# A change to a kernel

A Trainium2 kernel in raw Bass. Each change is traced through the code before it is run; then its result is given, and at the end why.

## The inputs

From the reference program:

~~~python
D_MODEL = 1024
BATCH = 1
SEQ = 256
DEPTH = 2
HEAD_DIM = 64
A_HEADS = 4
IDX_HEADS = 8
IDX_DIM = 64
DSA_TOPK_MAX = 256
DSA_IDX_SCALE = (IDX_HEADS ** -0.5) * (IDX_DIM ** -0.5)
B_HEADS = 4
MOBA_BLOCK = 256
MOBA_TOPK = 3
MOBA_Q_CHUNK = 64
C_HEADS = 8
Q_BLOCK = 128
D_FF = 2816
ROPE_THETA = 10000.0
RMS_EPS = 1e-6
A_WIDTH = A_HEADS * HEAD_DIM
B_WIDTH = B_HEADS * HEAD_DIM
C_WIDTH = C_HEADS * HEAD_DIM
MIX_WIDTH = A_WIDTH + B_WIDTH + C_WIDTH
IN_SIZES = (A_WIDTH, HEAD_DIM, HEAD_DIM, IDX_HEADS * IDX_DIM, IDX_DIM, IDX_HEADS,
            B_WIDTH, B_WIDTH, B_WIDTH,
            C_WIDTH, C_WIDTH, C_WIDTH, C_HEADS, C_WIDTH)
IN_WIDTH = sum(IN_SIZES)
CTX_LEN = 256
GRID_W = 64
N_EVEN = (DEPTH + 1) // 2
N_ODD = DEPTH // 2
EPS = 1e-6
ML_HEADS = 4
ML_DQK = 128
ML_DV = 128
ML_CHUNK = 64
ML_QK_W = ML_HEADS * ML_DQK
ML_W = ML_HEADS * ML_DV
ML_GATES = 4 * ML_HEADS
GLA_HEADS = 4
GLA_DK = 64
GLA_DV = 128
GLA_LR = 16
GLA_TAU = 16.0
GLA_CHUNK = 32
RW_HEAD = 64
def setup_inputs(seed=0):
    out = dict(first_inputs(seed))
    for name, value in second_inputs(seed + 1).items():
        if name != "x":
            out[name + "_2"] = value
    return out
def setup_inputs(seed=0):
    import zlib
    import numpy as np
    out = dict(_drawn_inputs(seed))
    spreads = {}
    factors = {'a_q_norm': 5.354,
     'a_k_norm': 4.771,
     'b_q_norm': 5.813,
     'b_k_norm': 6.247,
     'c_q_norm': 5.351,
     'c_k_norm': 4.983,
     'norm_g_2': 3.111,
     'ffn_conv_b_2': 8.0,
     'ev_conv_b_2': 200.0,
     'ev_gla_b_2': 5.902,
     'ev_head_g_2': 113.06,
     'rw_w1_2': 176.774,
     'rw_w2_2': 172.854,
     'rw_a0_2': 5.859,
     'rw_a1_2': 5.848,
     'rw_a2_2': 5.867,
     'rw_w0_2': 3.816}
    for name, (base, spread) in spreads.items():
        noise = np.random.default_rng([zlib.crc32(name.encode()), seed]).standard_normal(out[name].shape)
        drawn = base * np.exp(spread * noise) if base else spread * noise
        out[name] = jnp.asarray(drawn.astype(out[name].dtype))
    for name, factor in factors.items():
        out[name] = (out[name] * factor).astype(out[name].dtype)
    return out
~~~

## The kernel

This version passes the check below. Parts that the changes do not touch are left out, as marked.

~~~python
from contextlib import ExitStack
from collections import namedtuple
import numpy as np
import concourse.bass as bass
from concourse import mybir
F32 = mybir.dt.float32
F32R = mybir.dt.float32r
ALU = mybir.AluOpType
ACT = mybir.ActivationFunctionType
AX = mybir.AxisListType
E05 = float(np.exp(np.float64(-0.5)))
WS = 2048
# ... lines 13 to 15 left out
WHIGH = RING + NSLOT * WS
XHIGH = WHIGH + HIGHS * WS
XLOW = XHIGH + 4096
ARENA = XLOW + 4096
# ... lines 20 to 42 left out
        self.eng, self.step, self.steps, self.before = eng, step, 0, None
# ... lines 44 to 55 left out
    def tt(self, o, a, b, op, then=None):
        self.turn()
        self.done(self.eng.tensor_tensor(o, a, b, op), then)
    def tsc(self, o, a, s1, s2, op0, op1, then=None):
# ... lines 60 to 64 left out
    def stt(self, o, a, s, b, op0, op1, then=None):
        self.turn()
        self.done(self.eng.scalar_tensor_tensor(out=o, in0=a, scalar=s, in1=b, op0=op0, op1=op1), then)
    def copy(self, o, i, then=None):
        self.turn()
        self.done(self.eng.tensor_copy(o, i), then)
    def red(self, o, i, op, then=None):
        self.turn()
        self.done(self.eng.tensor_reduce(o, i, AX.X, op), then)
    def peak(self, o, i, then=None):
        self.turn()
        self.done(self.eng.tensor_reduce(o, i, AX.X, ALU.max, negate=True), then)
    def recip(self, o, i, then=None):
        self.turn()
        self.done(self.eng.reciprocal(o, i), then)
    def fill(self, o, v, then=None):
        self.turn()
        self.done(self.eng.memset(o, v), then)
    def top8(self, o, i, then=None):
        self.turn()
        self.done(self.eng.max(o, i), then)
    def drop8(self, o, m8, i, v, then=None):
        self.turn()
        self.done(self.eng.match_replace(o, m8, i, v), then)
    def scan(self, o, a, b, init, op0, op1, then=None):
        self.turn()
        self.done(self.eng.tensor_tensor_scan(o, a, b, init, op0, op1), then)
class Scalar(Line):
    def act(self, o, i, f, then=None, bias=0.0, scale=1.0, total=None):
        self.turn()
        if total is None:
            self.done(self.eng.activation(o, i, f, bias=bias, scale=scale), then)
        else:
            self.done(self.eng.activation(o, i, f, bias=bias, scale=scale, accum_out=total), then)
    def copy(self, o, i, then=None, scale=1.0):
        self.turn()
        self.done(self.eng.activation(o, i, ACT.Copy, scale=scale), then)
class Pool(Line):
    def tt(self, o, a, b, op, then=None):
        self.turn()
        self.done(self.eng.tensor_tensor(o, a, b, op), then)
class Tensor:
    def __init__(self, eng):
        self.eng, self.taken = eng, [()] * 8
    def bank(self, b, *taken_by):
        for tick in self.taken[b]:
            self.eng.wait_ge(*tick)
        self.taken[b] = taken_by
# ... lines 113 to 116 left out
    def mm(self, o, l, r, a, z, then=None):
        ins = self.eng.matmul(o, l, r, start=a, stop=z)
        if then is not None:
            ins.then_inc(*then.of.next(then.key))
    def tr(self, o, i, ident, then=None):
        ins = self.eng.transpose(o, i, ident[0:i.shape[0], 0:i.shape[0]])
# ... lines 123 to 126 left out
def bm(ap, n):
    return ap.unsqueeze(1).to_broadcast([ap.shape[0], n, ap.shape[1]])
# ... lines 129 to 131 left out
def tile_plan(dr):
    plan = []
    def mod_tile(l, m):
        plan.append((("mod", l, m // 2, m % 2), dr["w_mod"][l, m // 2, m % 2], WS))
    def ffn_tiles(i, gu, dn, mod=None):
        for f in range(22):
            plan.append((("gu", i, f), gu[f], WS))
            n, part = mod_parts(f)
            if mod is not None and part < 2:
                mod_tile(mod, 2 * n + part)
        for n in range(2):
            for g in range(6):
                w = 512 * min(4, 22 - 4 * g)
                plan.append((("dn", i, n, g), dn[n, g][:, 0:w], w))
                if mod is not None and n == 0 and g < 2:
                    mod_tile(mod, 22 + g)
    for l in range(2):
        ffn_tiles(2 * l, dr["f1_gu"][l], dr["f1_dn"][l])
        for n in range(8):
            for g in range(2):
                w = 4 * (512 if n < 7 else 208)
                plan.append((("in", l, n, g), dr["w_in"][l, n, g][:, 0:w], w))
        for m in range(8 * l, 8 * l + 8):
            mod_tile(0, m)
        for g in (1, 0):
            for n in range(2):
                plan.append((("out", l, n, g), dr["w_out"][l, n, g], WS))
        ffn_tiles(2 * l + 1, dr["f2_gu"][l], dr["f2_dn"][l])
    for j in range(7):
# ... lines 161 to 172 stand in the diff
    for i in (1, 0, 2):
        for j in range(4):
            plan.append((("rkv", i, j), dr["rkvr"][i, j], WS))
            if i == 1:
                for name in ((), ("ra1", "rw1"), (), ("rg1", "ra2"))[j]:
                    plan.append(((name,), dr[name], APART[name]))
    plan.append((("rw2",), dr["rw2"], WS))
    plan.append((("rwo", 0, 0), dr["rwo"][0, 0], WS))
    plan.append((("rg2",), dr["rg2"], 1024))
    for n, g in ((0, 1), (1, 0), (1, 1)):
        plan.append((("rwo", n, g), dr["rwo"][n, g], WS))
    ffn_tiles(5, dr["fu"][1], dr["fd"][1])
    return plan
# ... lines 186 to 193 left out
SPLIT = ("gu", "dn", "in", "out", "evf", "evt", "evo")
# ... lines 195 to 197 left out
def split_runs(keys):
    runs = [[]]
    for key in keys:
        if key[0] in SPLIT:
            if key in RUNS:
                runs.append([])
            runs[-1].append(key)
    return runs
def program(nc, dr, out):
    ctx = ExitStack()
    with ctx:
# ... lines 209 to 212 left out
        def signal(name, keys):
            return Signal(sem(name), keys)
        def in_turn(name, *parts):
            whole = signal(name, [(part, key) for part, keys in parts for key in keys])
            return [Part(whole, part) for part, _ in parts]
        psum = ctx.enter_context(nc.psum_tensor("psum", [128, 8, 512], F32))
        def bank(i):
            return psum[:, i, :]
        cst = sb("cst", [128, CN])
        prm = sb("prm", [128, PN])
        cx = sb("cx", [128, CXN])
# ... lines 224 to 231 left out
        def at(name, shape, where, dt=F32):
            return nc.alloc_sbuf_tensor_at(name, shape, dt, offset=base + 4 * where)
        AN = SLAB - ARENA
        ring = at("ring", [128, NSLOT, WS], RING)
        ring_low = at("ring_low", [128, NSLOT, WS], RING, F32R)
        w_high = at("w_high", [128, HIGHS, WS], WHIGH, F32R)
# ... lines 238 to 241 left out
        arena = at("arena", [128, AN], ARENA)
        wide = at("wide", [128, SLAB - WHIGH], WHIGH)
        SMALL_AT = {"ra1": wide[:, 24576:25088], "rw1": wide[:, 32000:33024], "rg1": hc[:, 0, :], "ra2": hc[:, 1, :]}
        def C(name):
            o, w = COFF[name]
            if name in CA or name in CB:
                return cx[:, o:o + w]
            return cst[:, o:o + w]
        def P(name):
            o, w = POFF[name]
            return prm[:, o:o + w]
        ident = C("ident")
        s3 = P("cc").rearrange("p (w k) -> p w k", w=2)
        mD = modD[:, :].rearrange("p (c k w) -> p c k w", c=4, k=8)
        mT = [x[:, :].rearrange("p (c k w) -> p c k w", c=6, k=8) for x in modT]
        ng2 = P("ng2").rearrange("p (l i k) -> p l i k", l=2, i=4)
# ... lines 258 to 261 left out
        plan = tile_plan(dr)
        width = {key: w for key, _, w in plan}
        runs = split_runs([key for key, _, _ in plan])
# ... lines 265 to 270 left out
        freed = [key for key, _, _ in plan if key != ("rw1",)]
        freed.insert(freed.index(("rkv", 1, 2)) + 1, ("rw1",))
        w_free = signal("w_free", freed)
# ... lines 274 to 276 left out
        for key, _, _ in plan:
# ... lines 278 to 301 left out
        ld_cst, ld_prm, ld_cx, ld_x, ld_ctx = [sem("ld_" + n) for n in ("cst", "prm", "cx", "x", "ctx")]
        ld_gain = [sem(f"ld_gain{l}") for l in range(2)]
        ld_cxc, ld_cxb = sem("ld_cxc"), sem("ld_cxb")
# ... lines 305 to 322 left out
        def products(o, l, r, a, z):
            return [(o, l[0], r[0], a, False), (o, l[0], r[1], False, False), (o, l[1], r[0], False, z)]
        def mms(T, specs, then=None):
            for n, (o, l, r, a, z) in enumerate(specs):
                T.mm(o, l, r, a, z, then if n == len(specs) - 1 else None)
        def trs(T, specs, then=None):
            for n, (o, i) in enumerate(specs):
                T.tr(o, i, ident, then if n == len(specs) - 1 else None)
# ... lines 331 to 356 left out
        def src_of(q):
            if q[0] == "f":
                g = P("ng")[:, ((q[1] % 2) * 2 + q[1] // 2) * 8:((q[1] % 2) * 2 + q[1] // 2) * 8 + 8]
                return h, (lambda k: g[:, k:k + 1]), None, 0, 256
            if q[0] == "m":
                g = P("ng")[:, (4 + q[1]) * 8:(4 + q[1]) * 8 + 8]
                return h, (lambda k: g[:, k:k + 1]), None, 0, 256
            l = 0 if q in (("e", 0), ("e", 1), ("c", 4, 0), ("c", 4, 1)) else 1
            part, w = (1 if q[0] == "c" else 0), q[-1]
            both = q != ("c", 5, 0)
            return ((hc if w else h), (lambda k: mD[:, 2 * part, k, w:w + 1]),
                    (lambda k: mT[l][:, 3 * part, k, w:w + 1]), 256 if both and not w else 0, 512 if both else 256)
        def scratch_of(q):
            if q in RAW:
                o = 15616 + 256 * q[1]
                return arena[:, o:o + 256].rearrange("p (t j) -> p t j", t=2), arena[:, 16128:16640]
            else:
                o = 14108 if q[0] == "c" else 13312
                x = arena[:, o:o + 3072]
            d = x[:, 256:512] if q == ("c", 4, 0) else x[:, 0:256]
            return d.rearrange("p (t j) -> p t j", t=2), x[:, 2048:2560]
        def whole_of(q, k):
# ... lines 379 to 381 left out
            return arena[:, o:o + 256]
# ... lines 383 to 413 left out
        def norm_squares(A, q, n, ts=range(2)):
# ... lines 415 to 559 left out
        def norm_pe(T, q, ks=range(8)):
# ... lines 561 to 599 left out
        def half_products(T, k, cols, b, wt, o, then=None):
            x_hi, x_lo = xh(512), xl(512)
# ... lines 602 to 699 left out
        def ffn_pe(T, i):
# ... lines 701 to 709 left out
            x_hi, x_lo = xh(tok), xl(tok)
            def gate_up(f, ks):
                key = ("gu", i, f)
                te.wait_ge(*(w_lo[key] if is_split(key) else landed(key)))
                wt = (high(key), low(key)) if is_split(key) else ()
# ... lines 715 to 740 left out
            for f in range(2 if late or i == 4 else 0, 22):
                gate_up(f, range(8))
                if i == 4:
                    n, part = mod_parts(f)
# ... lines 745 to 813 left out
        def ffn_act(A, i):
# ... lines 815 to 822 left out
            for f in range(22 if i >= 4 else 0):
                bg = bank(2 * (f % 3))
# ... lines 825 to 1047 left out
        TWO = range(2)
# ... lines 1049 to 1058 left out
        sums = arena[:, 18208:18240].rearrange("p (b h) -> p b h", b=2)
# ... lines 1060 to 1112 left out
        def mod_pe(T, l, n, g):
            place, spad, _ = spare_of(l, n)
            b = mod_bank(l, n)
            key = ("mod", l, n, g)
            if g == 0:
                T.bank(b, mod_ok[l, n])
                T.eng.wait_ge(*spad_ok[place])
            T.eng.wait_ge(*landed(key))
            w = raw(key)
            for k in range(4):
                T.mm(bank(b)[32 * k:32 * k + 32, :], spad[:, 32 * (4 * g + k):32 * (4 * g + k) + 32],
                     w[:, 512 * k:512 * k + 512], g == 0, g == 1, w_free(key) if k == 3 else None)
        def mod_turn_pe(T, l, n):
            _, _, mrow = spare_of(l, n)
            T.eng.wait_ge(*mr_ok[l, n])
            for q in range(4):
                T.mm(bank(mod_bank(l, n))[:, 2 * q:2 * q + 2], mrow[:, 128 * q:128 * q + 128], pick, True, True,
                     mt_mm((l, n)) if q == 3 else None)
        def mod_act(A, l, n):
            A.eng.wait_ge(*w_free["mod", l, n, 1])
            before = MODS.index((l, n)) - 1
            if before >= 0:
                A.eng.wait_ge(*mt_mm[MODS[before]])
            A.copy(spare_of(l, n)[2], bank(mod_bank(l, n)), mr_ok((l, n)))
        def mod_dve(D, l, n):
            D.eng.wait_ge(*mt_mm[l, n])
            o = modT[l][:, :].rearrange("p (k w) -> p k w", w=2)
            bias = P("bm")[:, 48 * l:48 * l + 48]
            D.tt(o[:, 4 * n:4 * n + 4, :], bank(mod_bank(l, n))[:, 0:8].rearrange("p (k w) -> p k w", w=2),
                 bc(bias[:, 4 * n:4 * n + 4], 2), ALU.add, mod_ok((l, n)))
# ... lines 1143 to 1155 left out
        def mixer_pe(T, l):
            te = T.eng
            x_hi, x_lo = xh(256), xl(256)
            behind = behind_pe(T, l)
            for n in range(8):
                w = WIN[n]
                for g in TWO:
                    key = ("in", l, n, g)
                    te.wait_ge(*w_lo[key])
                    wt = high(key), low(key)
# ... lines 1166 to 1200 left out
            for g in (1, 0):
                for n in TWO:
                    key = ("out", l, n, g)
                    te.wait_ge(*w_lo[key])
                    wt = high(key), low(key)
# ... lines 1206 to 1440 left out
        def mixer_dve(D, l):
# ... lines 1442 to 1451 left out
            for s in range(20):
# ... lines 1453 to 1460 left out
                if step and step[1] == 2:
                    mod_dve(D, 0, step[0])
# ... lines 1463 to 1495 left out
        def behind_dve(D, l):
# ... lines 1497 to 1513 left out
            def rotated(tb):
# ... lines 1515 to 1517 left out
                for i in TWO:
                    D.tt(r4[:, :, i, :], x4[:, :, 1 - i, :], bm(sins[:, tb, i, :], 22), ALU.mult)
                x3 = x.rearrange("p (h d) -> p h d", d=32)
                D.tt(x3, x3, bm(C("cos")[:, 32 * tb:32 * tb + 32], 44), ALU.mult)
# ... lines 1522 to 1525 left out
            for stop in range(16):
# ... lines 1527 to 1540 left out
                elif stop == 11:
                    summed(1)
                    ve.wait_ge(*in_a[l, 4, 1])
                    D.tt(u, PP[:, :, CF0:CF0 + 8], bm(P("fb")[:, 8 * l:8 * l + 8], 2), ALU.add)
# ... lines 1545 to 1589 left out
        def gate_of(q):
# ... lines 1591 to 1593 left out
            if q[0] == "c":
                y, scr = CY[:, 0:2] if q[-1] or q[1] == 5 else CY[:, 2:4], arena[:, 15360:15872]
            elif q[0] == "e":
                y, scr = YO[:, 0:2] if q[-1] else YO[:, 2:4], arena[:, 10256:10768]
# ... lines 1598 to 1606 left out
        def gate_squares(A, q, n, js=range(2)):
            dst, y, col, w, scr, sm, b = gate_of(q)
            if n == 0 and (q[0], q[-1]) != ("e", 0):
                A.act(small[:, 216:217], ident[:, 0:1], ACT.Sqrt)
# ... lines 1611 to 1618 left out
        def gate_pe(T, q):
            dst, y, col, w, scr, sm, b = gate_of(q)
            T.eng.wait_ge(*md_ok[1 if q[0] == "r" or q[1] == 5 else 0, 1 if q[0] == "c" else 0])
            for n in TWO:
                T.bank(b + n, gd_ok[q, n])
                for k in range(4):
                    T.mm(bank(b + n)[:, 128 * k:128 * k + 128], mD[:, col, 4 * n + k, w:w + 1].to_broadcast([128, 128]),
                         ident, True, True, gb_mm((q, n)) if k == 3 else None)
        def gate_mult(D, q, n, js=TWO):
# ... lines 1628 to 1638 left out
        def gate_add(D, q, n, js=range(2)):
# ... lines 1640 to 1650 left out
        FOUR = range(4)
        QK = arena[:, 0:4096]
        MV = arena[:, 4096:6160].rearrange("p (b h v) -> p b h v", b=4, h=4)
        MOG = arena[:, 6160:10256].rearrange("p (b n) -> p b n", b=4)
        Y8 = arena[:, 10256:14352].rearrange("p (b n) -> p b n", b=4)
        GLR = arena[:, 13840:14352]
        GQ = arena[:, 14352:16400].rearrange("p (c t) -> p c t", c=4)
        GV = arena[:, 16400:18448].rearrange("p (b n) -> p b n", b=4)
        MG = arena[:, 18448:18512].rearrange("p (b n) -> p b n", b=4)
# ... lines 1660 to 1666 stand in the diff
            wide[:, 7168 + 512 * i:7680 + 512 * i] for i in range(13)]
        GEX, GQT, GKT, GAT = (GEXA, GEXB), (GQTA, GQTB), (GKTA, GKTB), (GATA, GATB)
        GSS = wide[:, 13824:14208]
        RB, RG = [[arena[:, 10256 + 1024 * j + 512 * i:10768 + 1024 * j + 512 * i] for i in TWO] for j in TWO]
        gc, em, dn = [arena[:, 18512 + 32 * i:18544 + 32 * i] for i in range(3)]
# ... lines 1672 to 1674 left out
        cw = P("cw").rearrange("p (j c) -> p j c", j=3)
        gw = C("gw").rearrange("p (z m j) -> p z m j", z=2, m=5)
        STRICT = (cx[:, 768:896], cx[:, 896:1024])
        ED = cx[:, 0:512]
        cmk = cx[:, 1024:1152].rearrange("p (z m j) -> p z m j", z=2, m=2)
        SUMS = small[:, 0:32].rearrange("p (b h) -> p b h", h=8)
        ORD = ({0: 0, 1: 1, 2: 2, 3: 3}, {1: 0, 0: 1, 3: 2, 2: 3})
        DIAG = (C("U"), C("L"))
        bl = small[:, 64:68]
        def unit_at(t, d):
            return [(t - d) // 7] if (t - d) % 7 == 0 and 0 <= (t - d) // 7 < 4 else []
        ef_mm = signal("ef_mm", range(6))
# ... lines 1687 to 1695 stand in the diff
        row_mm = signal("row_mm", [(0, "b"), (0, "g"), (0, "gc"), (1, "b"), (1, "g"), (0, "em"), (1, "gc"), (1, "em")])
        row_d = signal("row_d", [(0, "b"), (0, "g"), (0, "m"), (0, "gc"), (0, "bm"), (0, "neg"), (1, "b"), (1, "g"),
                                 (1, "m"), (1, "gc"), (1, "bm"), (1, "neg")])
        row_a = signal("row_a", TWO)
        STEPS = [(t // 4, t % 4) for t in range(32)]
        ml_mm = signal("ml_mm", [x for j, ph in STEPS for x in
                                 ([("bm", j)] if ph == 0 else [])
# ... lines 1703 to 1764 left out
        def ev_entry_pe(T):
# ... lines 1766 to 1784 left out
            for k in range(8):
                T.eng.wait_ge(*xl_ok[("e", 0), k])
                for c in range(4):
                    chunk(c, k, LAT)
                    if k == 7:
                        for n, part in mod_behind(c):
                            mod_pe(T, 0, n, part)
        def ev_pe(T):
            te = T.eng
            ev_entry_pe(T)
            x_hi, x_lo = xh(512), xl(512)
            for c in range(4, 13):
# ... lines 1797 to 1799 left out
                T.bank(c % 4, ef_d[c] if c < 8 else ef_a[c])
                for k in range(8):
                    o = 256 * k + 128 * (c % 2)
                    mms(T, products(bank(c % 4), [y[:, o:o + 128] for y in (high(key), low(key))],
                                    [x_hi[:, k, :], x_lo[:, k, :]], k == 0, k == 7),
                        None if k < 7 else w_free(key) if c % 2 or c == 12 else ef_mm(c // 2))
                for n, part in mod_behind(c):
                    if part < 2:
# ... lines 1808 to 1842 stand in the diff
            for n, tbs in ((1, (0, 1)), (1, (2, 3))):
                for g in TWO:
                    key = ("evo", n, g)
                    te.wait_ge(*w_lo[key])
                    wt = high(key), low(key)
                    for tb in tbs:
# ... lines 1849 to 1852 left out
                        for k in FOUR:
                            then = None
                            if k == 3:
                                then = w_free(key) if tb == 3 else eo_mm((n, tb)) if g else None
                            mms(T, products(bank(b), [y[:, 4 * g + k, c] for y in (x_hi, x_lo)],
                                            [y[:, 512 * k:512 * k + 512] for y in wt], g == 0 and k == 0,
                                            g == 1 and k == 3), then)
# ... lines 1860 to 1865 stand in the diff
                b = turn_bank(k)
                T.bank(b, yl_ok[k])
                T.eng.wait_ge(*yn_ok[k])
                trs(T, [(bank(b)[:, 128 * tb:128 * tb + 128], Y8[:, tb, 128 * k:128 * k + 128]) for tb in FOUR], yt_mm(k))
            turn(YORD[0])
            turn(YORD[1])
            for m, k in enumerate(YORD):
# ... lines 1873 to 1877 left out
                wt = high(key), low(key)
                for tb in FOUR:
# ... lines 1880 to 1886 left out
                    mms(T, products(bank(tb), [y[:, k, c] for y in (x_hi, x_lo)], [y[:, o:o + 512] for y in wt],
# ... lines 1888 to 1910 left out
        def mlstm_pe(T):
            te = T.eng
            for t in range(4):
                for z in [x for x in TWO if t == x]:
# ... lines 1915 to 1918 left out
                    for tb in FOUR:
                        ks = before_of(z, tb)
                        for n, kb in enumerate(ks):
                            T.mm(bank(5)[0:4, 128 * tb:128 * tb + 128], MG[:, kb, 8 * z + 4:8 * z + 8],
# ... lines 1923 to 1925 left out
                    for tb in FOUR:
                        T.mm(bank(6)[0:4, 128 * tb:128 * tb + 128], MG[:, tb, 8 * z:8 * z + 4], ident, True, True,
# ... lines 1928 to 1936 left out
            te.wait_ge(*et_a[0, 3])
            for j, ph in STEPS:
                if ph == 0:
# ... lines 1940 to 1943 left out
                    T.mm(bank(5), ident[0:4, hd:hd + 1].to_broadcast([4, 128]), RM[z][0:4, :], True, True, ml_mm(("bm", j)))
# ... lines 1945 to 1953 left out
        def gates_turned(T, z, what):
# ... lines 1955 to 1959 left out
            else:
                b = 6 if z else 5
                T.bank(b, row_a[z])
                te.wait_ge(*row_d[z, "bm"])
                src = RB[z]
            trs(T, [(bank(b)[:, 4 * tb:4 * tb + 4], src[0:4, 128 * tb:128 * tb + 128]) for tb in FOUR], row_mm((z, what)))
        def mlstm_act(A):
            se = A.eng
            for t in range(4):
                if t > 1:
                    z = t - 2
                    se.wait_ge(*row_mm[z, "em"])
                    A.act(em[:, 16 * z:16 * z + 16], bank(6 if z else 5)[:, 0:16], ACT.Exp, row_a(z), scale=-1.0)
                yield
            for j, ph in STEPS:
                if ph == 1:
# ... lines 1976 to 1979 left out
                    for kb, lo, hi in (((0, 128, 512), (1, 256, 512), (2, 384, 512)),
                                       ((1, 0, 128), (1, 256, 512), (0, 256, 512), (3, 256, 384)))[z]:
                        col = 16 * z + 4 * kb + hd
                        A.act(MPT[z][:, kb, lo:hi], bank(5)[:, lo:hi], ACT.Exp, ml_a(("off", j)) if kb == 2 + z else None,
                              bias=gc[:, col:col + 1])
                if ph == 2:
                    hd, z, kbs = stage_of(j)
                    se.wait_ge(*ml_d["e", j])
                    for kb in kbs:
                        col = 16 * z + 4 * kb + hd
                        A.act(MPT[z][:, kb, 128 * kb:128 * kb + 128], ED[:, 128 * kb:128 * kb + 128], ACT.Exp,
                              ml_a(("diag", j)) if kb == kbs[3] else None, bias=gc[:, col:col + 1])
                if (j, ph) == (7, 2):
                    A.act(small[:, 216:217], ident[:, 0:1], ACT.Sqrt)
# ... lines 1994 to 2007 left out
        def rows_in_act(A):
# ... lines 2009 to 2011 left out
            def rows(k):
                A.eng.wait_ge(*yt_mm[k])
                A.act(xh(512)[:, k, :], bank(turn_bank(k)), ACT.Identity, yh_ok(k), scale=P("hg2")[:, k:k + 1])
# ... lines 2015 to 2025 left out
        def mlstm_dve(D):
            ve = D.eng
            for t in range(4):
                for z in [x for x in TWO if t == x + 1]:
                    ve.wait_ge(*row_mm[z, "gc"])
                    D.copy(gc[:, 16 * z:16 * z + 16], bank(7)[:, 0:16], row_d((z, "gc")))
                    D.tt(RB[z][0:4, :], RB[z][0:4, :], RM[z][0:4, :], ALU.add, row_d((z, "bm")))
# ... lines 2033 to 2046 left out
            for j, ph in STEPS:
                if ph == 0:
                    ve.wait_ge(*ml_mm["bm", j])
                    if j:
                        ve.wait_ge(*ml_a["diag", j - 1])
                    D.stt(ED.rearrange("p (b t) -> p b t", b=4), bm(STRICT[j % 2], 4), -1e30,
# ... lines 2053 to 2140 left out
        def gla_pe(T):
            te = T.eng
            for t in TICKS:
                if t < 28:
# ... lines 2145 to 2148 left out
                    for c in FOUR:
                        T.mm(bank(0)[:, 128 * c:128 * c + 128], LA[:, c, 256 * z + 128 * hp:256 * z + 128 * hp + 128], w,
# ... lines 2151 to 2189 left out
        def scores(T, i):
# ... lines 2191 to 2199 left out
            elif kind == 4:
                for a in TWO:
                    T.bank(3 + a, gl_a["hi", u, a])
                    T.mm(bank(3 + a), ident[0:4, 8:9].to_broadcast([4, 128]), cst[0:4, 0:512], True, False)
# ... lines 2204 to 2233 left out
        def gla_act(A):
            se = A.eng
            for t in TICKS:
                for u in unit_at(t, 6):
# ... lines 2238 to 2240 left out
                    A.act(GEX[i % 2], GDX, ACT.Exp, gl_a(("ex", i)), scale=1.0 / 16)
                    A.act(GDX, GDX, ACT.Exp, gl_a(("ne", i)), scale=-1.0 / 16)
                if t < 28 and t % 7 != 5:
# ... lines 2244 to 2246 left out
                    A.act(GEX[t % 2], bank(0), ACT.Exp, gl_a(("ex", t)), scale=1.0 / 16)
# ... lines 2248 to 2363 left out
            y = Y8[:, :, 256 * u:256 * u + 256]
            D.tt(y, y, MOG[:, :, 256 * u:256 * u + 256], ALU.mult)
        def negated(D, i):
            x, a, b = log_parts(i)
            D.stt(a, x, -1.0, x, ALU.mult, ALU.min, lsn_d(i))
# ... lines 2369 to 2375 stand in the diff
                    small[:, 144 + 32 * z:160 + 32 * z].rearrange("p (b n) -> p b n", b=4))
        def ev_act(A):
            se = A.eng
            norm_act(A, ("e", 0))
            for c in range(13):
                se.wait_ge(*ef_done(c))
                p = bank(c % 4)
                if c < 8:
                    A.act(q4[:, c, :, :], p.rearrange("p (s t) -> p s t", s=2), ACT.Identity, ef_a(c),
                          scale=cw[:, 1, c:c + 1], bias=P("cb")[:, c:c + 1])
# ... lines 2386 to 2392 stand in the diff
                for n, part in mod_behind(c):
                    if part == 1:
# ... lines 2395 to 2405 stand in the diff
                    elif n == 1:
                        A.act(MOG[:, tb, 0:512], p, ACT.Sigmoid, then)
                    elif n == 2:
# ... lines 2409 to 2424 stand in the diff
            for g in (1, 0):
                split_on(split_act, A, ("evo", 0, g))
            for tb in (0, 2):
                se.wait_ge(*eo_mm[0, tb])
                A.copy(YO[:, tb, 0:512], bank(tb), eo_a((0, tb)))
# ... lines 2430 to 2442 left out
        def ev_dve(D):
# ... lines 2444 to 2447 left out
            for c in range(13):
                if c < 8:
                    x = bank(c % 4).rearrange("p (s t) -> p s t", s=2)
                    y = q4[:, c, :, :]
                    ve.wait_ge(*ef_a[c])
                    D.stt(y[:, :, 1:256], x[:, :, 0:255], cw[:, 0, c:c + 1], y[:, :, 1:256], ALU.mult, ALU.add)
                    D.stt(y[:, :, 0:255], x[:, :, 1:256], cw[:, 2, c:c + 1], y[:, :, 0:255], ALU.mult, ALU.add, ef_d(c))
                for n, part in mod_behind(c):
                    if part == 2:
                        mod_dve(D, 0, n)
                if c % 2 or c == 12:
# ... lines 2459 to 2486 stand in the diff
                split_on(split_dve, D, ("evo", 0, g))
            for tb in (1, 3):
                ve.wait_ge(*(w_free["evo", 0, 0] if tb == 3 else eo_mm[0, tb]))
                D.copy(YO[:, tb, 0:512], bank(tb), eo_d((0, tb)))
# ... lines 2491 to 2528 left out
        wv_high = parts_at("wv_high0", 29952, WS), parts_at("wv_high1", 6144, WS)
        HIGH_AT = {(1, 0): parts_at("wk_high0", 14336, WS), (1, 1): parts_at("wk_high1", 18432, WS)}
# ... lines 2531 to 2536 left out
        mu = P("mu").rearrange("p (i k) -> p i k", i=6)
        kv = P("kv").rearrange("p (i k) -> p i k", i=3)
# ... lines 2539 to 2548 left out
        lx = P("lnx").rearrange("p (i k) -> p i k", i=2)
# ... lines 2550 to 2671 left out
        def scan_pe(T, g):
# ... lines 2673 to 2703 left out
            def turn(o, x, then=None):
                for v in TWO:
                    T.tr(o[:, v], x[:, 2 * v:2 * v + 2, :].rearrange("p u t -> p (u t)"), ident, then if v else None)
# ... lines 2707 to 2712 left out
            def with_state(key, terms, l):
                part = (key[0], key[1] + "v")
                take(key)
                cross(False, rows(single(g, key)), terms, mm(part), True)
# ... lines 2717 to 3066 left out
        def lead(one, other, between=()):
# ... lines 3068 to 3113 left out
        def x_parts_high(A, i, cs=range(8)):
# ... lines 3115 to 3117 left out
        def x_parts_low(D, i, cs=range(8)):
# ... lines 3119 to 3121 left out
        def mix_block(D, i, to, c, then, lo=0):
# ... lines 3123 to 3462 left out
        def _(eng):
# ... lines 3464 to 3466 left out
            D.tt(pick, ident[:, 0:2], ident[:, 32:34], ALU.add)
            for i in (64, 96):
                D.tt(pick, pick, ident[:, i:i + 2], ALU.add)
# ... lines 3470 to 3482 left out
        def _(eng):
# ... lines 3484 to 3486 left out
            eng.dma_start(gn, dr["hg"][0]).then_inc(ld_gain[0], 16)
            eng.wait_ge(*rope_ok[0, 0, 1])
            eng.dma_start(gn, dr["hg"][1]).then_inc(ld_gain[1], 16)
            eng.wait_ge(*h_ok[("m", 1), 1, 1])
            eng.dma_start(cx[:, 0:1152], dr["cxc"]).then_inc(ld_cxc, 16)
            eng.wait_ge(*ml_a["diag", 7])
            eng.wait_ge(*gl_d["cm", 3])
            eng.dma_start(cx[:, 0:CXB], dr["cxb"]).then_inc(ld_cxb, 16)
            lead(scan_pool(G, 0), scan_pool(G, 1))
        @block.sync
        def _(eng):
            eng.dma_start(cst[:, :], dr["cst"]).then_inc(ld_cst, 16)
            eng.dma_start(h[:, :, :], dr["x"]).then_inc(ld_x, 16)
            eng.dma_start(prm[:, :], dr["prm"]).then_inc(ld_prm, 16)
            for key, src, w in plan:
                if key == ("gu", 0, 3):
                    eng.dma_start(cx[:, 0:CXA], dr["cxa"]).then_inc(ld_cx, 16)
                if key == ("gu", 0, 5):
                    eng.dma_start(hc[:, :, :], dr["ctx"]).then_inc(ld_ctx, 16)
# ... lines 3506 to 3520 left out
def constants():
# ... lines 3522 to 3524 left out
    out["ident"] = (i == j)
# ... lines 3526 to 3531 left out
    out["tri"] = -np.concatenate([0 * i + 0 * j, i <= j, 0 * i + 0 * j + 1], 1)
    out["cmask"] = np.concatenate([0.0 * (i + j), np.where(j <= i, 0.0, -1e30)], 1)
# ... lines 3534 to 3536 left out
    off, at = {}, 0
# ... lines 3538 to 3543 left out
def params(x):
    out = {}
    out["ng"] = cols(np.concatenate([x["ffn1_norm"], x["ffn2_norm"], x["mix_norm"]]))
# ... lines 3547 to 3550 left out
def tile_nk(w, widths, order=None):
    K, N = w.shape
    KC = K // 128
    G4 = (KC + 3) // 4
    out = np.zeros((len(widths), G4, 128, 2048), w.dtype)
    at = 0
    for n, wd in enumerate(widths):
        for g in range(G4):
            kc = min(4, KC - 4 * g)
            b = w[512 * g:512 * g + 128 * kc, at:at + wd].reshape(kc, 128, wd).transpose(1, 0, 2)
            out[n, g, :, 0:kc * wd] = b.reshape(128, kc * wd)
        at += wd
    return out
# ... lines 3564 to 3566 left out
def perm1():
    sizes = dict(aq=256, ak=64, av=64, iq=512, ik=64, iw=8, bq=256, bk=256, bv=256, cq=512, ck=512, cv=512, cf=8,
                 cg=512)
    at, pos = 0, {}
# ... lines 3571 to 3573 left out
    return np.concatenate([pos[k] for k in ("iq ik aq ak bq bk cq ck iw cf av bv cv cg").split()])
def layout(x):
    x = {k: np.asarray(v) for k, v in x.items()}
    a = {"cst": np.concatenate(list(CONST.values()), 1)}
    a["cxa"] = np.concatenate(list(CA.values()), 1)
    a["cxb"] = np.concatenate(list(CB.values()), 1)
    p = params(x)
    a["prm"] = np.concatenate(list(p.values()), 1)
    a["x"] = x["x"][0].reshape(2, 128, 1024).transpose(1, 0, 2)
    a["ctx"] = x["ctx_2"][0].reshape(2, 128, 1024).transpose(1, 0, 2)
    for n, s in (("f1", "ffn1"), ("f2", "ffn2")):
        a[n + "_gu"] = np.concatenate([np.stack([tile_col(x[s + "_w_gate"][l]) for l in range(2)]),
                                       np.stack([tile_col(x[s + "_w_up"][l]) for l in range(2)])], 3)
        a[n + "_dn"] = np.stack([tile_nk(x[s + "_w_down"][l], [512] * 2) for l in range(2)])
    pm = perm1()
    a["w_in"] = np.stack([tile_nk(x["w_in"][l][:, pm], [512] * 7 + [208]) for l in range(2)])
    a["w_out"] = np.stack([tile_nk(x["w_out"][l], [512] * 2) for l in range(2)])
    a["hg"] = np.stack([np.tile(np.concatenate(
# ... lines 3592 to 3594 left out
def kernel(**inputs):
# ... lines 3596 to 3601 left out
    arrays, dr = {}, {}
    for name, v in a.items():
        arrays["in_" + name] = v
        dr[name] = nc.dram_tensor("in_" + name, v.shape, mybir.dt.from_np(v.dtype), kind="ExternalInput").ap()
    out = nc.dram_tensor("out_0", (128, 2, 1024), F32, kind="ExternalOutput").ap()
    program(nc, dr, out)
# ... lines 3608 to 3610 left out
def level_sums(i, j):
    out = []
    for z in range(2):
        def to(ref):
            return (i <= ref if z == 0 else i >= ref).astype(np.float64)
        out.append(to(j) - to(j // 8 * 8 + 4))
        for m in (8, 16, 32, 64):
            d = to(j) - to(j // (2 * m) * 2 * m + (m if z else m - 1))
            out.append(np.where((j % (2 * m) >= m) == (z == 0), d, -d))
    return np.concatenate(out, 1)
def block_masks():
# ... lines 3622 to 3625 left out
    return np.concatenate([near, nextto] + back, 1)
def more_constants(out):
# ... lines 3628 to 3637 left out
    for name, parts in (("near", [near, near.T, near]), ("ms", [p < q, p > q]), ("mi", [p <= q, p >= q]),
                        ("joins", joins + [x.T for x in joins]), ("eye", [p == q])):
        out[name] = np.tile(np.concatenate(parts, 1), (2, 1))
# ... lines 3641 to 3643 left out
    out["tri2"] = -E05 * np.concatenate([a <= b, a < b, a >= b, a > b], 1)
def colsF(a):
    return a.reshape(-1, 22, 128).transpose(2, 0, 1).reshape(128, -1)
def more_params(out, x):
    out["ng2"] = cols(x["norm_g_2"])
    out["cc"] = cols(np.concatenate([x["c_2"].reshape(1, 1024), x["c_ctx_2"].reshape(1, 1024)]))
    out["bm"] = cols(x["b_mod_2"].reshape(-1, 1024))
    out["cw"] = cols(x["ev_conv_w_2"][0])
    out["cb"] = cols(x["ev_conv_b_2"])
    out["bg"] = np.tile(x["ev_b_gates_2"], (128, 1))
# ... lines 3654 to 3660 left out
def more_layout(a, x):
# ... lines 3662 to 3667 left out
    a["cxc"] = np.concatenate([np.tile(x["ev_gla_b_2"].reshape(1, 512), (128, 1)), w2p, i > j, i < j,
# ... lines 3669 to 3672 left out
    a["ra2"] = np.concatenate([x["rw_a2_2"][0], np.zeros((64, 1024), np.float32)])
# ... lines 3674 to 3678 left out
    a["rw2"] = np.concatenate([w2[0:64], w0[0:64], w0[64:128], w2[64:128]]).reshape(2, 128, 1024).transpose(1, 0, 2).reshape(128, 2048)
    a["rkvr"] = np.stack([tile_col(x["rw_w_rkv_2"][0, i], 256) for i in range(3)])
    a["rwo"] = tile_nk(x["rw_w_o_2"][0], [512] * 2)
    a["w_mod"] = np.stack([tile_nk(x["w_mod_2"][l], [512] * 12) for l in range(2)])
    wu = x["ffn_w_up_2"]
    a["fu"] = np.concatenate([np.stack([tile_col(wu[l][:, 0:2816]) for l in range(2)]),
                              np.stack([tile_col(wu[l][:, 2816:]) for l in range(2)])], 3)
    a["fd"] = np.stack([tile_nk(x["ffn_w_down_2"][l], [512] * 2) for l in range(2)])
    w = x["ev_w_in_2"][0]
    sizes = (("mq", 512), ("mk", 512), ("mv", 512), ("mo", 512), ("mg", 16), ("gq", 256), ("gk", 256), ("gv", 512),
             ("gg", 512), ("glr", 32))
    at, s = 0, {}
    for k, v in sizes:
        s[k] = w[:, at:at + v]
        at += v
    f = np.zeros((1024, 14 * 128), w.dtype)
# ... lines 3695 to 3702 stand in the diff
CB = {k: CONST.pop(k) for k in ("tri2", "near", "ms", "mi", "bones", "joins", "eye", "hs")}
COFF, CN = offsets(CONST)
COFFA, CXA = offsets(CA)
COFFB, CXB = offsets(CB)
COFF.update(COFFA)
COFF.update(COFFB)
CXN = max(CXA, CXB)
~~~

## The check

Each version is built for the chip and then run in the instruction-level simulator with its race detector on. The run must end, and the outputs must be finite and agree with the reference within bounds. A version can fail by a data race, a semaphore race, a deadlock, NaN or inf, wrong values, a read of memory that it has not written, or a refusal by the build. The simulator fills memory that was never written with NaN and refuses most reads of bytes that still belong to an earlier tile.

## Change 1, to the kernel above

~~~diff
--- before.py
+++ after.py
@@ -161,12 +161,11 @@
         plan.append((("evf", j), dr["evf"][j], WS))
         for m in {5: (21, 22), 6: (23,)}.get(j, (16 + j,)):
             mod_tile(0, m)
-    for n in range(5):
+    for n in range(4):
         for g in range(2):
-            w = 4 * (512 if n < 4 else 16)
-            plan.append((("evt", n, g), dr["evt"][n, g][:, 0:w], w))
-            if n < 4:
-                mod_tile(1, 2 * n + g)
+            plan.append((("evt", n, g), dr["evt"][n, g], WS))
+            for part in ((g,), (0, 1), ())[0 if n < 3 else 1 + g]:
+                mod_tile(1, 2 * n + part)
     for n, g in EVO:
         plan.append((("evo", n, g), dr["evo"][n, g], WS))
     ffn_tiles(4, dr["fu"][0], dr["fd"][0], 1)
@@ -1660,7 +1659,7 @@
         SLOTS = [high_of["evo", n, g] for n, g in EVO[0:3]]
         LA = wide[:, 2048 * SLOTS[0]:2048 * SLOTS[0] + 2048].rearrange("p (b n) -> p b n", b=4)
         MPF = [wide[:, 2048 * i:2048 * i + 2048] for i in SLOTS[1:]]
-        LS1, LS2 = [x.rearrange("p (b n) -> p b n", b=4) for x in MPF]
+        LS = [arena[:, 11024 + 1024 * z:12048 + 1024 * z].rearrange("p (b n) -> p b n", b=4) for z in TWO]
         MPT = [x.rearrange("p (k t) -> p k t", k=4) for x in MPF]
         RM = [wide[:, 6144 + 512 * i:6656 + 512 * i] for i in TWO]
         GEXA, GEXB, GDX, GQTA, GQTB, GKTA, GKTB, GKZ, GATA, GATB, GQB, GKBT, CMT = [
@@ -1687,9 +1686,9 @@
         ef_a = signal("ef_a", range(13))
         ef_d = signal("ef_d", range(8))
         es_ok = signal("es_ok", range(8))
-        et_mm = signal("et_mm", [(n, tb) for n in range(5) for tb in range(3)])
+        et_mm = signal("et_mm", ["gates"] + [(n, tb) for n in FOUR for tb in range(3)])
         et_a = signal("et_a", [(n, tb) for n in FOUR for tb in FOUR])
-        et_d = signal("et_d", FOUR)
+        et_d = signal("et_d", ["gates"])
         la_mm, la_ok = [signal(n, FOUR) for n in ("la_mm", "la_ok")]
         LOGS = (1, 2, 0, 3)
         lsn_d, lsn_a, lsn_ok = [signal(n, LOGS) for n in ("lsn_d", "lsn_a", "lsn_ok")]
@@ -1808,35 +1807,44 @@
                         mod_pe(T, 0, n, part)
                     else:
                         mod_turn_pe(T, 0, n)
-            for n in range(5):
-                w = 512 if n < 4 else 16
+            for n in FOUR:
+                if n == 3:
+                    te.wait_ge(ld_cxc, 16)
+                    for q in TWO:
+                        for z in TWO:
+                            b = 2 + 2 * q + z
+                            T.bank(b, la_ok[2 * q + z])
+                            for a in TWO:
+                                T.mm(bank(b)[:, 256 * a:256 * a + 256],
+                                     GLR[32 * z:32 * z + 16, 256 * q + 128 * a:256 * q + 128 * a + 128],
+                                     cx[:, 512:768][32 * z:32 * z + 16, :], True, True, la_mm(2 * q + z) if a else None)
                 for g in TWO:
                     key = ("evt", n, g)
                     te.wait_ge(*w_lo[key])
                     wt = high(key), low(key)
                     for tb in FOUR:
-                        b = (4 + 4 * n + tb) % 7
+                        b = row_bank(n, tb)
                         if g == 0:
-                            T.bank(b, et_a[n, tb] if n < 4 else et_d[tb])
+                            T.bank(b, et_a[n, tb])
                         c = slice(128 * tb, 128 * tb + 128)
                         for k in FOUR:
                             then = None
                             if k == 3:
                                 then = w_free(key) if tb == 3 else et_mm((n, tb)) if g else None
-                            mms(T, products(bank(b)[:, 0:w], [y[:, 4 * g + k, c] for y in (x_hi, x_lo)],
-                                            [y[:, w * k:w * k + w] for y in wt], g == 0 and k == 0, g == 1 and k == 3), then)
+                            mms(T, products(bank(b), [y[:, 4 * g + k, c] for y in (x_hi, x_lo)],
+                                            [y[:, 512 * k:512 * k + 512] for y in wt], g == 0 and k == 0, g == 1 and k == 3), then)
+                        if (n, g, tb) == (0, 0, 1):
+                            te.wait_ge(*ef_a[12])
+                            T.bank(7, et_d["gates"])
+                            for a in FOUR:
+                                T.mm(bank(7)[:, 16 * a:16 * a + 16], GLR[64:80, 128 * a:128 * a + 128], ident[64:80, 64:80],
+                                     True, True, et_mm("gates") if a == 3 else None)
                         if n and g == 0 and tb == 2:
                             mod_turn_pe(T, 1, n - 1)
-                    if n < 4:
-                        mod_pe(T, 1, n, g)
-            te.wait_ge(ld_cxc, 16)
-            te.wait_ge(*ef_a[12])
-            for tb in FOUR:
-                for z in TWO:
-                    b = 2 * (tb % 2) + z
-                    T.bank(b, la_ok[tb])
-                    T.mm(bank(b)[:, 0:256], GLR[32 * z:32 * z + 16, 128 * tb:128 * tb + 128],
-                         cx[:, 512:768][32 * z:32 * z + 16, :], True, True, la_mm(tb) if z else None)
+                        if (n, g, tb) == (3, 1, 2):
+                            mod_turn_pe(T, 1, 3)
+                    for part in ((g,), (0, 1), ())[0 if n < 3 else 1 + g]:
+                        mod_pe(T, 1, n, part)
             both(gla_pe(T), mlstm_pe(T))
             mlstm_values(T, 7)
             rows_in_pe(T)
@@ -1860,6 +1868,8 @@
                     if n and g == 0 and 0 in tbs:
                         gate_pe(T, ("e", 1))
                         gate_pe(T, ("e", 0))
+        def row_bank(n, tb):
+            return (4 + 4 * n + tb + 4 * (n == 3)) % 7
         def rows_in_pe(T):
             x_hi, x_lo = xh(512), xl(512)
             def turn(k):
@@ -2369,7 +2379,7 @@
         def log_parts(i):
             if i in (0, 3):
                 s = slice(256, 512) if i else slice(0, 256)
-                return [x[:, :, s] for x in (LA, LS1, LS2)]
+                return LA[:, :, s], LS[i // 3], LS[i // 3]
             z = i - 1
             return (MG[:, :, 8 * z + 4:8 * z + 8],
                     small[:, 128 + 32 * z:144 + 32 * z].rearrange("p (b n) -> p b n", b=4),
@@ -2386,7 +2396,7 @@
                 elif c < 12:
                     A.copy(GQ[:, c - 8, :], p, ef_a(c), scale=0.125 if c < 10 else 1.0)
                 else:
-                    A.copy(GLR[0:48, :], p[0:48, :], ef_a(c))
+                    A.copy(GLR[0:80, :], p[0:80, :], ef_a(c))
                 if 1 <= c <= 8:
                     se.wait_ge(*ef_d[c - 1])
                     A.act(q4[:, c - 1, :, :], q4[:, c - 1, :, :], ACT.Silu, es_ok(c - 1))
@@ -2395,11 +2405,20 @@
                         mod_act(A, 0, n)
                 if c % 2 or c == 12:
                     split_on(split_act, A, ("evf", c // 2))
-            for n in range(5):
+            for n in FOUR:
                 split_on(split_act, A, ("evt", n, 0))
-                for tb in FOUR if n < 4 else ():
+                if n == 3:
+                    for i in LOGS:
+                        x, a, b = log_parts(i)
+                        se.wait_ge(*lsn_d[i])
+                        A.act(b, a, ACT.Exp)
+                    for i in LOGS:
+                        x, a, b = log_parts(i)
+                        A.act(a, b, ACT.Ln, lsn_a(i), bias=1.0)
+                    mod_act(A, 1, 3)
+                for tb in FOUR:
                     se.wait_ge(*(w_free["evt", n, 1] if tb == 3 else et_mm[n, tb]))
-                    p = bank((4 + 4 * n + tb) % 7)
+                    p = bank(row_bank(n, tb))
                     then = et_a((n, tb))
                     if n == 0:
                         A.copy(MV[:, tb, :, 0:128], p.rearrange("p (h v) -> p h v", h=4), then)
@@ -2409,16 +2428,9 @@
                         A.copy(GV[:, tb, :], p, then)
                     else:
                         A.act(MOG[:, tb, 512:1024], p, ACT.Silu, then)
-                if n < 4:
+                if n < 3:
                     mod_act(A, 1, n)
                 split_on(split_act, A, ("evt", n, 1))
-            for i in LOGS:
-                x, a, b = log_parts(i)
-                se.wait_ge(*lsn_d[i])
-                A.act(b, a, ACT.Exp)
-            for i in LOGS:
-                x, a, b = log_parts(i)
-                A.act(a, b, ACT.Ln, lsn_a(i), bias=1.0)
             A.act(small[:, 216:217], ident[:, 0:1], ACT.Exp)
             both(gla_act(A), mlstm_act(A))
             rows_in_act(A)
@@ -2459,28 +2471,32 @@
                     split_on(split_dve, D, ("evf", c // 2))
             mod_final(D, 0, 1)
             D.fill(MV[:, :, :, 128:129], 1.0)
-            for n in range(5):
+            for n in FOUR:
+                if n == 3:
+                    ve.wait_ge(ld_cxc, 16)
+                    ve.wait_ge(*w_free["evt", 2, 1])
+                    for q in TWO:
+                        for z in TWO:
+                            ve.wait_ge(*la_mm[2 * q + z])
+                            D.tt(LA[:, 2 * q:2 * q + 2, 256 * z:256 * z + 256], bank(2 + 2 * q + z).rearrange("p (b n) -> p b n", b=2),
+                                 bm(cx[:, 256 * z:256 * z + 256], 2), ALU.add, la_ok(2 * q + z))
+                    for i in (0, 3):
+                        negated(D, i)
                 for g in TWO:
                     if n and g == 0:
                         mod_dve(D, 1, n - 1)
+                    if n == 0 and g == 0:
+                        ve.wait_ge(*et_mm["gates"])
+                        D.tt(MG, bank(7)[:, 0:64].rearrange("p (b n) -> p b n", b=4), bm(P("bg"), 4), ALU.add, et_d("gates"))
+                        for i in (1, 2):
+                            negated(D, i)
                     split_on(split_dve, D, ("evt", n, g))
-            for tb in FOUR:
-                ve.wait_ge(*(w_free["evt", 4, 1] if tb == 3 else et_mm[4, tb]))
-                D.tt(MG[:, tb, :], bank((20 + tb) % 7)[:, 0:16], P("bg"), ALU.add, et_d(tb))
-            for i in (1, 2):
-                negated(D, i)
-            ve.wait_ge(ld_cxc, 16)
-            for tb in FOUR:
-                ve.wait_ge(*la_mm[tb])
-                b = 2 * (tb % 2)
-                D.tt(LA[:, tb, 0:256], bank(b)[:, 0:256], cx[:, 0:256], ALU.add)
-                D.tt(LA[:, tb, 256:512], bank(b + 1)[:, 0:256], cx[:, 256:512], ALU.add, la_ok(tb))
-            for i in (0, 3):
-                negated(D, i)
             for i in LOGS:
                 x, a, b = log_parts(i)
                 ve.wait_ge(*lsn_a[i])
                 D.stt(x, x, 0.0, a, ALU.min, ALU.subtract, lsn_ok(i))
+            mod_dve(D, 1, 3)
+            ve.wait_ge(*w_free["evt", 3, 1])
             both(gla_dve(D), mlstm_dve(D))
             rows_in_dve(D)
             for g in (1, 0):
@@ -3695,8 +3711,9 @@
     f[:, 0:1536] = np.concatenate([s[k] for k in ("mq", "mk", "gq", "gk")], 1)
     f[:, 1536:1552] = s["glr"][:, 0:16]
     f[:, 1568:1584] = s["glr"][:, 16:32]
+    f[:, 1600:1616] = s["mg"]
     a["evf"] = tile_col(f, 256)
-    a["evt"] = tile_nk(np.concatenate([s[k] for k in ("mv", "mo", "gv", "gg", "mg")], 1), [512] * 4 + [16])
+    a["evt"] = tile_nk(np.concatenate([s[k] for k in ("mv", "mo", "gv", "gg")], 1), [512] * 4)
     a["evo"] = tile_nk(x["ev_w_out_2"][0], [512] * 2)
 CONST = constants()
 CA = {k: CONST.pop(k) for k in ("cos", "sins", "tri", "cmask")}
~~~

### Trace

1. The hunks, in order.
 - `tile_plan`: `evt` shrinks from 10 tiles to 8. For n = 3, `((g,), (0, 1), ())[1 + g]` places both mod tiles after g = 0 and none after g = 1.
 - `LS` replaces `LS1`/`LS2`: arena 11024:12048 and 12048:13072 instead of two high slots.
 - Signals: `et_mm` gains "gates" first and loses n = 4; `et_d` has only "gates".
 - PE: the gates product goes to bank 7 inside evt (0,0); the `la` products go to banks 2 to 5 before evt (3,0); `mod_turn_pe(T, 1, 3)` moves to (3,1,2).
 - `row_bank` is new.
 - `log_parts` returns one buffer twice for i = 0 and 3.
 - ACT: GLR copies 80 rows; the logs and `mod_act(A, 1, 3)` move to the start of n = 3.
 - DVE: the gates add moves to n = 0, the `la` adds to n = 3; `mod_dve(D, 1, 3)` and a wait on `w_free["evt", 3, 1]` follow the logs.
 - Layout: `mg` goes to f columns 1600:1616.

2. Does the plan order match use? For n = 3 the plan gives evt(3,0), mod(1,3,0), mod(1,3,1), evt(3,1). PE runs the same: g = 0 frees its tile at tb 3, the loop over `((g,), (0, 1), ())[1]` runs `mod_pe` for parts 0 and 1, then g = 1. For n < 3 it is evt, mod, evt, mod on both sides. `w_free` counts in plan order, so the two lists agree.

3. Gates data. Chunk 12 starts at f column 1536, so column 1600 is its row 64. `f` has 14*128 columns, and `np.zeros` fills the gaps, so rows 0:80 of bank 0 are all computed. `A.copy(GLR[0:80, :], p[0:80, :], ef_a(c))` writes rows 64:80 before `te.wait_ge(*ef_a[12])` passes. The product `GLR[64:80, ...]` with `ident[64:80, 64:80]` has K = 16 at start partition 64 in both operands, a start the Trainium skill's TensorE page admits (0/32/64/96), and gives [128,16] into `bank(7)[:, 16 * a:16 * a + 16]`. Each has start True; a later start clears bits, not data, and nothing accumulates here. DVE adds `bm(P("bg"), 4)`, shape [128,4,16], the same as MG. The values are those of the old path.

4. Bank 7: could a mod use still be live? `T.bank(7, et_d["gates"])` waits on whatever holds it; `mod_pe` registers `mod_ok[l, n]`, which DVE raises after reading the turned result. A later `mod_pe(T, 1, 0, 0)` on that bank waits for `et_d["gates"]`. The body of `mod_bank` is left out, but `T.bank` tracks whichever bank it names.

5. Is there a cycle at n = 0? DVE waits on `et_mm["gates"]` before `split_on(..., ("evt", 0, 0))`. PE reaches the gates after evt(0,0) tb 0 and 1, needing only `w_lo["evt", 0, 0]`, which the earlier `evf` split calls must already supply, since in the old code too PE's evt(0,0) preceded any dependent ACT copy. The `split_on` body is not printed. No wait on DVE's later instructions is visible.

6. Row banks: n = 0 gives 4,5,6,0; n = 1 gives 1,2,3,4; n = 2 gives 5,6,0,1; n = 3 gives (20+tb)%7 = 6,0,1,2. The `la` banks are 2,3,4,5, last held by et_a(1,1), (1,2), (1,3), (2,0). All are raised by ACT before its n = 3 steps. Row n = 3, tb 3 takes bank 2 and waits `la_ok[0]`. ACT reads `bank(row_bank(n, tb))`, the same function, and it is defined in `program` before any generator runs.

7. `la` values. PE writes `bank(b)[:, 256 * a:...]` from tokens 256q+128a, so tb = 2q+a. DVE reads b = 2, n = 256 into `LA[:, 2 * q:2 * q + 2, 256 * z:...]` with bias `cx[:, 256 * z:...]`. The bias and weight halves match the removed code. `la_mm` and `la_ok` count 0,1,2,3 on both sides. The two row tiles (z = 0, 1) write different banks, so the row-tile collision in the Trainium skill's PSUM page does not arise.

8. Is the LA slot free at n = 3? Wide offset 6144 for RM is consistent with three high slots. If slots rotate by three, `EVO[0]` follows evt(3,1), so its slot was evt(2,1)'s. `ve.wait_ge(*w_free["evt", 2, 1])` is exactly that wait. evt(3,0) and evt(3,1) use the other two slots, now MPT only. The slot table is unseen, but the printed wait suits it.

9. MPT, RM and the GLA buffers cover the high slots and x parts that PE reads until evt(3,1). ACT waits `w_free["evt", 3, 1]` at n = 3 tb 3, before `gla_act` and `mlstm_act`. DVE lost its wait on evt(4,1), and `ve.wait_ge(*w_free["evt", 3, 1])` replaces it before `both(gla_dve(D), mlstm_dve(D))`.

10. LS in the arena: 11024:13072 lies inside Y8, below GLR (13840) and below the `e` norm scratch (13312). RB and RG (10256:12304) overlap it. Their printed writer is `D.tt(RB[z]...)`, and `row_d` holds the b, g and m steps, all DVE steps after the last `D.stt` on LS. Does the mod spare overlap? `spad` uses 256 columns and `mrow` 512; 10256+768 = 11024, which suggests LS was placed just behind it, yet `spare_of` is left out.

11. In-place logs: `negated` writes a; ACT waits `lsn_d[i]`, takes Exp over the same bytes, then Ln with bias 1, raising `lsn_a`. The input is not needed again, since `D.stt(x, x, 0.0, a, ...)` uses only the Ln result and LA. The order of `lsn_d` is 1,2 at n = 0 and 0,3 at n = 3, matching LOGS. Exp to Ln on one engine depends on `turn`, as every Line call does.

12. Does n = 3 deadlock? ACT blocks on `lsn_d[3]`; DVE needs `la_mm[3]`, PE needs et_a(2,0), already raised by ACT. Then `mod_act(A, 1, 3)` needs `w_free["mod", 1, 3, 1]` and `mt_mm[(1, 2)]`. PE issues the turn of (1,2) at (3,0,2) after `mr_ok`, given at the end of ACT's n = 2. `mod_pe(T, 1, 3, 0)` waits `mod_ok[1, 2]`; DVE gives that at n = 3, g = 0, after `negated`. PE at (3,1,2) then waits `mr_ok[1, 3]`, which ACT issues before its row copies. DVE's `mod_dve(D, 1, 3)` waits `mt_mm[1, 3]` and needs nothing later. No cycle closes in the printed lines; ring depth is unseen.

13. Moved reads: MG is written at n = 0 at 18448:18512, beyond GV's end, and `small` 128:192 now lives longer; no printed access in between touches either. ED over `cx` is written by DVE after its own bias reads. GLR's last PE read completes before `la_mm[3]`, which DVE waits on.

14. Weighing: no printed line yields a fault. The riskiest new access is DVE's early write of LA into a high slot while evt tiles are still being multiplied; `ve.wait_ge(*w_free["evt", 2, 1])` closes it. What remains is the unseen spare area, slot table and ring depth. The forecast is that the version will pass.

Verdict before the run: it passes the check (chance of passing: 82 in 100).

### Result

The version passed the check. It also gave the right result on a Trainium2 chip.

## Why change 1 passed

A near version failed with a data race:

~~~text
PsumBankConflict: PSUM bank conflict (core 0): PE WRITE(psum) and the earlier PE WRITE(psum) both use PSUM bank 2, partitions 0-31, and nothing orders them: the earlier instruction is PE instruction #6343 and engine PE is only synchronized with PE instructions through #6274. PSUM collision: two Tensor Engine matmuls from different row tiles (stationary operands at SBUF partitions 0 and 32, tiling mode 32x128) write the same PSUM bank quadrant (partitions 0-127 and 0-127) without ordering. The PE array runs different row tiles of one tiling mode concurrently; on trn2 this is NRT error 1004 (PSUM_COLLISION) at 4 or more fp32 columns per matmul and silently wrong sums at 1-2 columns.
[cut]
~~~

From that version to this one:

~~~diff
--- before.py
+++ after.py
@@ -1811,10 +1811,12 @@
                 if n == 3:
                     te.wait_ge(ld_cxc, 16)
-                    for tb in FOUR:
-                        b = (16 + tb) % 7
-                        T.bank(b, la_ok[tb])
+                    for q in TWO:
                         for z in TWO:
-                            T.mm(bank(b)[:, 256 * z:256 * z + 256], GLR[32 * z:32 * z + 16, 128 * tb:128 * tb + 128],
-                                 cx[:, 512:768][32 * z:32 * z + 16, :], True, True, la_mm(tb) if z else None)
+                            b = 2 + 2 * q + z
+                            T.bank(b, la_ok[2 * q + z])
+                            for a in TWO:
+                                T.mm(bank(b)[:, 256 * a:256 * a + 256],
+                                     GLR[32 * z:32 * z + 16, 256 * q + 128 * a:256 * q + 128 * a + 128],
+                                     cx[:, 512:768][32 * z:32 * z + 16, :], True, True, la_mm(2 * q + z) if a else None)
                 for g in TWO:
                     key = ("evt", n, g)
@@ -2474,7 +2476,9 @@
                     ve.wait_ge(ld_cxc, 16)
                     ve.wait_ge(*w_free["evt", 2, 1])
-                    for tb in FOUR:
-                        ve.wait_ge(*la_mm[tb])
-                        D.tt(LA[:, tb, :], bank((16 + tb) % 7), cx[:, 0:512], ALU.add, la_ok(tb))
+                    for q in TWO:
+                        for z in TWO:
+                            ve.wait_ge(*la_mm[2 * q + z])
+                            D.tt(LA[:, 2 * q:2 * q + 2, 256 * z:256 * z + 256], bank(2 + 2 * q + z).rearrange("p (b n) -> p b n", b=2),
+                                 bm(cx[:, 256 * z:256 * z + 256], 2), ALU.add, la_ok(2 * q + z))
                     for i in (0, 3):
                         negated(D, i)
~~~

The easiest place to break is the GLR product moved in front of evt n = 3. Its stationary operand is `GLR[32 * z:32 * z + 16, ...]`, so z = 0 and z = 1 start at SBUF partitions 0 and 32 and are different row tiles. The PE may run them at once, and program order does not keep their PSUM writes apart. `b = 2 + 2 * q + z` gives z = 0 banks 2 and 4, and z = 1 banks 3 and 5. The two matmuls that share a bank differ only in `a`, so they are in the same row tile and write different columns.

The near version used `b = (16 + tb) % 7` outside the z loop. At tb = 0 that is bank 2 for both z, in columns 0:256 and 256:512. Disjoint columns do not help: the message names bank 2 and row tiles at 0 and 32. The pair is likely that of tb = 0.

The rule is in the message and in the Trainium skill's PSUM page: two row tiles of one tiling mode must not write one bank quadrant unordered. At 256 columns per matmul the page and message give error 1004 (not run here). The old code was safe through `b = 2 * (tb % 2) + z`. The DVE add follows the new layout with `bank(2 + 2 * q + z)`.

The trace in hindsight. The forecast was right. Step 7 decided it: it names the row-tile rule and the separate banks for z. Step 14 ranks the early LA write as riskiest instead, which the near run does not bear out.

Step 5 is false at "needing only `w_lo["evt", 0, 0]`": before the gates product PE also waits for banks 4 and 5 through `T.bank`, for `ef_a[12]`, and for the holder of bank 7. None of these waits needs the DVE work queued behind the gates in the printed lines.

Steps 4, 5, 8, 10 and 12 lean on the left-out `mod_bank`, split, slot table, `spare_of` and ring depth; the result settles these for the checker and the chip run.

To carry over. When small-K matmuls are repacked into PSUM banks, list for each bank quadrant the start partitions of the stationary operands: if two of one tiling mode differ and nothing orders the writes, disjoint columns do not make them safe.
